# A change to a kernel

A Trainium2 kernel in raw Bass. Each change is traced through the code before it is run; then its result is given, and at the end why.

## The inputs

From the reference program:

~~~python
D_MODEL = 1024
BATCH = 1
SEQ = 256
DEPTH = 1
MEM_LEN = 256
BLOCK = 128
WINDOW = 128
EPS = 1e-6
DA_HEADS = 8
DA_HEAD_DIM = 64
DA_V_DIM = 2 * DA_HEAD_DIM
WA_HEADS = 16
WA_KV_HEADS = 4
WA_HEAD_DIM = 64
XA_HEADS = 4
XA_HEAD_DIM = 256
N_BRANCH = 3
DA_QK_W = DA_HEADS * 2 * DA_HEAD_DIM
DA_V_W = DA_HEADS * DA_V_DIM
WA_Q_W = WA_HEADS * WA_HEAD_DIM
WA_KV_W = WA_KV_HEADS * WA_HEAD_DIM
XA_W = XA_HEADS * XA_HEAD_DIM
GATE_W = N_BRANCH * D_MODEL
IN_WIDTHS = (DA_QK_W, DA_QK_W, DA_V_W, WA_Q_W, WA_KV_W, WA_KV_W, XA_W, GATE_W)
IN_W = sum(IN_WIDTHS)
N_EXPERTS = 16
EC_FACTOR = 2
D_EXPERT = 2048
LAMBDA_STD = 0.1
DEPTH_2 = 2
N_MIXERS = 2
HEAD_DIM = 64
N_HEADS = D_MODEL // HEAD_DIM
MIX_WIDTH = N_HEADS * HEAD_DIM
N_KV_A = max(1, N_HEADS // 8)
N_KV_B = max(1, N_HEADS // 4)
MOBA_BLOCK = 256
MOBA_TOPK = 3
MOBA_Q_CHUNK = 16
ROPE_THETA = 10000.0
NORM_EPS = 1e-5
NEG = -1e30
N_LAYERS_A = (DEPTH_2 + 1) // 2
N_LAYERS_B = DEPTH_2 // 2
DEPTH_3 = 2
D_FF = 2816
def setup_inputs(seed=0):
    out = dict(first_inputs(seed))
    for name, value in second_inputs(seed + 1).items():
        if name != "x":
            out[name + "_2"] = value
    for name, value in third_inputs(seed + 2).items():
        if name != "x":
            out[name + "_3"] = value
    return out
def setup_inputs(seed=0):
    import zlib
    import numpy as np
    out = dict(_drawn_inputs(seed))
    spreads = {}
    factors = {'mem_norm_g': 2.672, 'da_lambda_k2': 4.067}
    for name, (base, spread) in spreads.items():
        noise = np.random.default_rng([zlib.crc32(name.encode()), seed]).standard_normal(out[name].shape)
        drawn = base * np.exp(spread * noise) if base else spread * noise
        out[name] = __import__('jax').numpy.asarray(drawn.astype(out[name].dtype))
    for name, factor in factors.items():
        out[name] = (out[name] * factor).astype(out[name].dtype)
    return out
~~~

## The kernel

This version passes the check below. Parts that the changes do not touch are left out, as marked.

~~~python
from contextlib import ExitStack
import numpy as np
import concourse.bass as bass
from concourse import mybir
F32 = mybir.dt.float32
FR = mybir.dt.float32r
ALU = mybir.AluOpType
ACT = mybir.ActivationFunctionType
AX = mybir.AxisListType
P = 128
T = 256
D = 1024
# ... lines 13 to 21 left out
for _n, _c in (("attn_norm_g", 8), ("mem_norm_g", 8), ("ffn_norm_g", 8), ("final_norm_g", 8), ("norm_g_2", 16),
# ... lines 23 to 27 left out
def const_tables():
    p = np.arange(P)
    q = (np.arange(2)[None, :, None] * P + p[:, None, None]).astype(np.int64)
    k = np.arange(T)[None, None, :]
    dist = np.abs(q - k)
    out = {}
    out["ident"] = np.eye(P)
    out["d1"] = dist.reshape(P, -1)
    out["d2"] = np.where(dist <= 128, dist, 1e32).reshape(P, -1)
    seen = np.r_[0:P, T:2 * T]
    out["ma"] = np.where((q - k >= 0) & (q - k < 128), 0.0, -1e30).reshape(P, -1)[:, seen]
    out["mb"] = np.where(q - k >= 0, 0.0, -1e30).reshape(P, -1)[:, seen]
    inv = np.float32(10000.0) ** (-np.arange(0, 64, 2, dtype=np.float32) / np.float32(64))
    ang = np.arange(T, dtype=np.float32)[None, :] * inv[p % 32][:, None].astype(np.float32)
    out["cos"] = np.cos(ang)
    out["sin"] = np.sin(ang)
    r = np.zeros((P, P))
    for m in range(P):
        if m % 64 < 32:
            r[m + 32, m] = -1.0
        else:
            r[m - 32, m] = 1.0
# ... lines 50 to 55 stand in the diff
    out["upp"] = (t < s) * 1.0
    out["uppi"] = (t <= s) * 1.0
    out["eye64"] = (t == s) * 1.0
    out["ml0"] = ((t // 2 == s // 2) & (t % 2 == 1) & (s % 2 == 0)) * 1.0
    for i, b in enumerate((2, 4, 8, 16, 32)):
        same = (t // (2 * b)) == (s // (2 * b))
        out["mu%d" % (i + 1)] = (same & (t % (2 * b) < b) & (s % (2 * b) >= b)) * 1.0
    out["reset"] = np.tile((np.arange(T) % 64 != 0) * 1.0, (P, 1))
    sel = np.zeros((P, 8, 32))
    selt = np.zeros((P, 8, P))
# ... lines 66 to 71 left out
    return {n: a.astype(np.float32) for n, a in out.items()}
# ... lines 73 to 86 left out
        self.sem, self.n, self.at, self.dry = sem, 0, {}, True
    def inc(self, *names):
        self.n += 1
        for name in names:
            self.mark(name)
        return self.sem, 1
    def mark(self, name):
        assert self.at.setdefault(name, self.n) == self.n, name
    def val(self, name):
        return self, self.at.get(name, 0) if self.dry else self.at[name]
# ... lines 97 to 105 left out
    def new(self, *marks):
        for count, v in marks:
            if v > self.seen.get(count, 0):
                self.seen[count] = v
                yield count.sem, v
class Dry:
# ... lines 112 to 115 left out
    tensor_tensor = tensor_scalar = scalar_tensor_tensor = tensor_copy = reciprocal = tensor_reduce = same
    memset = max = match_replace = tensor_tensor_scan = affine_select = bn_stats = bn_aggr = same
class Ring:
    def __init__(self, *ids):
        self.ids, self.i = ids, 0
    def next(self):
        self.i += 1
        return self.ids[(self.i - 1) % len(self.ids)]
# ... lines 124 to 126 left out
        self.before, self.pair_before = [], None
def weave(a, b, ra=1, rb=1):
    live, at = {0: a, 1: b}, [0, 0]
# ... lines 130 to 136 left out
def run(g):
    for _ in g:
        pass
def F(ap, n=8):
    return ap.rearrange("p (f t) -> p f t", f=n)
# ... lines 142 to 156 left out
class Program:
    def __init__(self, nc, A, out, ctx):
# ... lines 159 to 170 left out
        self.cst, self.vec, self.sm = sb("cst", NCONST), sb("vec", NVEC), sb("sm", 1024)
        self.xw, self.ptw, self.tw = self.U_(41, 3), self.U_(44, 1), self.U_(45, 2)
        self.late = self.U_(40, 3)
        self.ps = ctx.enter_context(nc.psum_tensor("ps", [P, 8, 512], F32))
        self.pe, self.act = Count(sem("tensor_wrote")), Count(sem("scalar_wrote"))
        self.dve, self.pool = Count(sem("vector_wrote")), Count(sem("gpsimd_wrote"))
# ... lines 177 to 179 left out
        self.router_in = Landed(sem("router_landed"))
# ... lines 181 to 184 left out
        sm = self.sm
# ... lines 186 to 189 left out
        self.RSTD, self.SM2 = sm[:, 512:768], sm[:, 768:1024]
        self.IDN = self.C("ident")
# ... lines 192 to 204 left out
    def B(self, i, n=1):
        return self.U_(12 + 2 * i, 2 * n)
# ... lines 207 to 210 left out
    def C(self, name):
        return (self.late if name in LATE else self.cst)[:, COFF[name]:COFF[name] + CT[name]]
    def V(self, name, i=0):
        o = VEC[name][0] + i
        return self.vec[:, o:o + 1]
    def bank(self, name):
        return self.ps[:, self.where.get(name, 0), :]
    def plan(self):
        A = self.A
        self.loads, self.at = [], {}
        slots, rows = list(range(4)), lambda src: src.rearrange("(k p) n -> p k n", p=P)
        count, pairs, in_unit, in_pair, ring, landed = [0], [0], {}, {}, [0, 1], {}
        def add(parts, n=0):
# ... lines 224 to 237 left out
        def columns(name, src, c0, ncols):
# ... lines 239 to 263 left out
        def ffn(name, l, idx):
# ... lines 265 to 353 left out
        before = self.loads[q].pair_before
        at = self.at
# ... lines 356 to 366 left out
    def over(self, stage):
        return [c.val(("over", stage)) for c in (self.pe, self.act, self.dve, self.pool)]
# ... lines 369 to 372 left out
    def sync(self, e):
        S, A = Met(), self.A
        e.dma_start(self.B(0), A["xT"]).then_inc(*self.first_in.one())
        for q in self.order:
            load = self.loads[q]
            if q == self.at["out"]:
                for w in S.new(self.dve.val("lam_sums")):
                    e.wait_ge(*w)
                e.dma_start(self.WR, A["w_router"].rearrange("(k p) n -> p k n", p=P)).then_inc(*self.router_in.one())
# ... lines 382 to 396 left out
            elif q == 3:
                e.dma_start(self.sm[:, 0:16], A["wa_sink"].partition_broadcast(P)).then_inc(*self.rest_in.one())
                e.dma_start(self.sm[:, 16:32], A["sinks_a_2"].partition_broadcast(P)).then_inc(*self.rest_in.one())
# ... lines 400 to 402 left out
        for tt in range(2):
# ... lines 404 to 414 left out
    def a_hi(self, e, i, h):
# ... lines 416 to 419 left out
        e.activation(self.WH[load.pair][:, c], self.base(i)[:, c], ACT.Copy).then_inc(*self.act.inc(("hi", i, h)))
# ... lines 421 to 440 left out
    def take(self, b, name, *freed):
        now = [count.val(event) for count, event in self.bank_free[b]]
        self.bank_free[b] = freed
        self.where[name] = b
        return now
# ... lines 446 to 452 left out
        free = self.take(b, (name, c), *freed(c))
# ... lines 454 to 466 left out
        free = [self.take(ring.next(), (name, c), *freed(c)) for c in range(2)]
# ... lines 468 to 480 left out
    def t_idle(self, e, b, n):
        free = self.take(b, "idle")
        for i in range(n):
            for w in self.Tw.new(*free):
                e.wait_ge(*w)
            e.matmul(self.ps[:, b, 0:T], self.C("ones"), self.cst[:, 0:T], start=True, stop=True)
# ... lines 487 to 525 left out
    def t_wide(self, e, name, c, q, x, ready, ring, freed, first=False, between=None):
        two = self.R_(4 * self.loads[q].pair, 8).rearrange("p (a n) -> p a n", a=2)
        w = [two[:, :, o:o + BIG].rearrange("p a (k n) -> p a k n", k=8) for o in (0, BIG)]
        banks = [ring.next() for _ in range(2)]
        free = [self.take(b, (name, c, tt), *freed(c, tt)) for tt, b in enumerate(banks)]
        order = [(tt, h) for tt in range(2) for h in range(2)] if first else [(tt, h) for h in range(2) for tt in range(2)]
        for n, (tt, h) in enumerate(order):
# ... lines 533 to 545 left out
        n, at = nk // 2, self.at[name]
        free = {(tt, f): self.take(self.QB[tt, f], (name, tt, f), *freed(tt, f)) for tt in range(2) for f in range(2)}
# ... lines 548 to 565 left out
        for tt in range(2):
# ... lines 567 to 569 left out
    def t_bound(self, e, name, tt, whole=False):
# ... lines 571 to 579 left out
    def a_bound(self, e, name, eps, dst=None, ready=(), ahead=None):
        for tt in range(2):
            for w in self.Aw.new(self.dve.val((name, tt, "aggr"))):
                e.wait_ge(*w)
            e.activation(self.RS[:, tt:tt + 1], self.MV[:, 2 * tt + 1:2 * tt + 2], ACT.Sqrt, bias=self.EPS[eps]).then_inc(*self.act.inc((name, tt, "sd")))
            if ahead and tt == 0:
                self.a_upto(e, ahead)
            for f in range(2 if dst is not None else 0):
                for w in self.Aw.new(self.pe.val(("ps", name, "t", tt, f)), *ready):
                    e.wait_ge(*w)
                e.activation(F(dst)[:, 4 * f:4 * f + 4, tt * P:(tt + 1) * P], g4(self.bank((name, "t", tt, f))),
                             ACT.Copy).then_inc(*self.act.inc((name, "h", tt, f)))
    def a_sqrt_table(self, e):
        for w in self.Aw.new(self.dve.val("eps")):
            e.wait_ge(*w)
        e.activation(self.sm[:, 500:501], self.EPS[1e-5], ACT.Sqrt).then_inc(*self.act.inc())
    def v_bound(self, e, name, banks, old, scale, rows, rows_landed, pair, ahead=None):
        dve, X = self.dve, self.X
        g, b = self.U_(rows, 2)[:, 0:1024], self.U_(rows, 2)[:, 1024:2048]
        stats = self.sm[:, 400:424].rearrange("p (t c s) -> p t c s", t=2, c=2)
        for tt in range(2):
# ... lines 601 to 618 left out
            for f in range(2):
# ... lines 620 to 622 left out
                e.scalar_tensor_tensor(out=X[:, tt, c], in0=X[:, tt, c], scalar=mv[:, 0:1], in1=g[:, c], op0=ALU.subtract,
                                       op1=ALU.mult).then_inc(*dve.inc(n("gained", f)))
                if f == 0:
                    for w in self.Vw.new(self.act.val(n("sd"))):
                        e.wait_ge(*w)
                    e.reciprocal(r, r).then_inc(*dve.inc(n("rstd")))
# ... lines 629 to 651 left out
    def v_proj(self, e, name, n, evacuate=None):
        for c in range(n):
            self.v_ahead(e, self.at[name] + c)
            yield
            if evacuate:
                evacuate(e, name, c)
            yield
    def a_copy(self, dst, scale=None):
        def evacuate(e, name, c):
# ... lines 661 to 663 left out
            e.activation(dst[:, 2 * c:2 * c + 2, :], it(self.bank((name, c))), ACT.Copy, **kw).then_inc(*self.act.inc(("out", name, c)))
        return evacuate
    def halves_of(self, c):
        for tt in range(2 if c % 2 else 0):
            yield c // 2, tt, slice(c // 2 * 512, c // 2 * 512 + 512)
    def a_copy_rows(self, dst):
        def evacuate(e, name, load):
            for c, tt, v in self.halves_of(load):
                for w in self.Aw.new(self.pe.val(("ps", name, c, tt))):
                    e.wait_ge(*w)
                e.activation(dst[:, tt, v], self.bank((name, c, tt)), ACT.Copy).then_inc(*self.act.inc(("out", name, c, tt)))
# ... lines 675 to 677 left out
    def a_copy_tm(self, dst, n=256):
        def evacuate(e, name, c):
            for w in self.Aw.new(self.pe.val(("ps", name, c))):
                e.wait_ge(*w)
            e.activation(dst[:, :, c * 256:c * 256 + n], tm(self.bank((name, c))[:, 0:2 * n]),
                         ACT.Copy).then_inc(*self.act.inc(("out", name, c)))
# ... lines 684 to 688 left out
    def t_rms(self, e, name, tmp, ring, fs=range(8), first=True, last=True):
        if first:
            self.rms_free = self.take(ring.next(), name, (self.act, (name, "sd")))
        for n, f in enumerate(fs):
            for w in self.Tw.new(*self.rms_free, self.act.val((name, "sq", f // 2))):
                e.wait_ge(*w)
            m = e.matmul(self.bank(name)[:, 0:T], self.C("ones"), F(tmp)[:, f, :], start=first and n == 0, stop=last and n == len(fs) - 1,
                         skip_group_check=True)
        if last:
            m.then_inc(*self.pe.inc(("ps", name)))
# ... lines 699 to 708 left out
    def a_normed(self, e, name, dst, pair, fs=range(8), ready=()):
        for f in fs:
            for w in self.Aw.new(self.dve.val((name, "o", f)), *ready):
                e.wait_ge(*w)
            e.activation(F(pair[0])[:, f, :], F(dst)[:, f, :], ACT.Copy).then_inc(*self.act.inc((name, "h", f)))
    def a_sd(self, e, name, eps):
        for w in self.Aw.new(self.pe.val(("ps", name)), self.dve.val("eps")):
            e.wait_ge(*w)
        e.activation(self.RSTD, self.bank(name)[:, 0:T], ACT.Sqrt, bias=self.EPS[eps]).then_inc(*self.act.inc((name, "sd")))
    def v_rstd(self, e, name):
        for w in self.Vw.new(self.act.val((name, "sd"))):
            e.wait_ge(*w)
        e.reciprocal(self.RSTD, self.RSTD).then_inc(*self.dve.inc((name, "rstd")))
    def v_normed(self, e, name, src, dst, gain, pair=None, dst_ready=()):
        for f in range(10):
            if f < 8:
                for w in self.Vw.new(self.dve.val((name, "rstd")), *dst_ready):
                    e.wait_ge(*w)
                e.scalar_tensor_tensor(out=F(dst)[:, f, :], in0=F(src)[:, f, :], scalar=self.V(*gain(f)), in1=self.RSTD,
                                       op0=ALU.mult, op1=ALU.mult).then_inc(*self.dve.inc((name, "o", f)))
            if f >= 2 and pair:
                g = f - 2
                for w in self.Vw.new(self.dve.val((name, "o", g)), self.act.val((name, "h", g))):
                    e.wait_ge(*w)
                e.tensor_tensor(F(pair[1])[:, g, :], F(dst)[:, g, :], f_(F(pair[0])[:, g, :]),
                                ALU.subtract).then_inc(*self.dve.inc((name, "l", g)))
            yield
    def a_split(self, e, name, src, pair, ready, fs=range(8), scale=1.0):
        for f in fs:
            for w in self.Aw.new(*ready(f)):
                e.wait_ge(*w)
            e.activation(F(pair[0])[:, f, :], F(src)[:, f, :], ACT.Copy, scale=scale).then_inc(*self.act.inc((name, "h", f)))
    def v_split(self, e, name, src, pair, fs=range(8), scale=1.0):
        for f in fs:
# ... lines 743 to 748 left out
            else:
                e.scalar_tensor_tensor(out=lo, in0=s, scalar=scale, in1=hi, op0=ALU.mult, op1=ALU.subtract).then_inc(*done)
    def t_to_tm(self, e, name, src, ring, ready, act_alone=False):
        for tt in range(2):
            for h in range(2):
                b = ring.next()
                free = self.take(b, (name, tt, h), ((self.dve if h and not act_alone else self.act), ("out", name, tt, h)))
                for i in range(4):
                    f = 4 * h + i
                    for w in self.Tw.new(*free, *ready):
                        e.wait_ge(*w)
                    m = e.transpose(self.ps[:, b, i * P:(i + 1) * P], src[:, f, tt * P:(tt + 1) * P], self.IDN)
                m.then_inc(*self.pe.inc(("ps", name, tt, h)))
    def a_to_tm(self, e, name, dst, hs=(0,)):
        for tt in range(2):
            for h in hs:
                for w in self.Aw.new(self.pe.val(("ps", name, tt, h))):
                    e.wait_ge(*w)
                e.activation(dst[:, tt, 512 * h:512 * h + 512], self.bank((name, tt, h)), ACT.Copy).then_inc(*self.act.inc(("out", name, tt, h)))
    def v_to_tm(self, e, name, dst):
        for tt in range(2):
# ... lines 770 to 790 left out
        at = self.rows_of(causal)
# ... lines 792 to 825 left out
    def a_attention(self, e, name, n, sink, maps, out, causal=False):
        at = self.rows_of(causal)
        def places(i):
            for m in range(maps):
                for w in self.Aw.new(self.pe.val(("ps", name, "pt", i, m)), *([self.pe.val(("ps", name, "v", i - 1))] if i else [])):
                    e.wait_ge(*w)
                e.activation(self.PT()[:, m, 0:at[1].stop], self.ps[:, 4 + m, 0:at[1].stop], ACT.Copy).then_inc(*self.act.inc((name, "p", i, m)))
        for i in range(n):
# ... lines 834 to 838 left out
            for g in range(4):
# ... lines 840 to 842 left out
                e.activation(d, d, ACT.Exp, bias=st[:, g:g + 1],
                             accum_out=st[:, 4 + g:5 + g]).then_inc(*self.act.inc((name, "e", i, g)))
            if sink:
                for w in self.Aw.new(self.dve.val((name, "sink", i))):
                    e.wait_ge(*w)
                e.activation(st[:, 12:16], st[:, 12:16], ACT.Exp).then_inc(*self.act.inc((name, "e", i, 4)))
# ... lines 849 to 857 left out
    def v_attention(self, e, name, n, bias, sink=None, lam=None, causal=False):
        dve, at = self.dve, self.rows_of(causal)
        def normed(i):
# ... lines 861 to 869 left out
            e.reciprocal(r, s).then_inc(*dve.inc((name, "r", i)))
# ... lines 871 to 887 left out
        for i in range(n):
# ... lines 889 to 909 left out
            if causal:
                n2 = nm.rearrange("p (m q) -> p m q", m=2)
                for qt in range(2):
                    e.tensor_reduce(n2[:, :, qt], X[:, :, at[qt]], AX.X, ALU.max, negate=True).then_inc(*dve.inc(*(done if qt else ())))
            else:
                e.tensor_reduce(nm, X.rearrange("p m (q k) -> p (m q) k", q=2), AX.X, ALU.max, negate=True).then_inc(*dve.inc(*done))
# ... lines 916 to 954 left out
    def a_pv_pair(self, name, dst):
        def out(e, i):
            for w in self.Aw.new(self.pe.val(("ps", name, "v", i))):
                e.wait_ge(*w)
            e.activation(dst(i), self.bank((name, "v", i))[:, 0:T], ACT.Copy).then_inc(*self.act.inc((name, "o", i)))
        return out
    def mix_places(self):
        B, R = self.B, self.R
# ... lines 963 to 970 left out
    def t_mix(self, e):
        DB, KB, OB = Ring(0, 1), Ring(2, 3, 4, 5, 6, 7, 0, 1), Ring(6, 7)
# ... lines 973 to 1056 left out
    def a_mix(self, e):
# ... lines 1058 to 1072 left out
        e.activation(self.LV[:, 2:4], self.LV[:, 0:2], ACT.Exp).then_inc(*act.inc("lam_exp"))
# ... lines 1074 to 1085 left out
        def da_out(e, i):
            for w in self.Aw.new(self.pe.val(("ps", "da", "v", i)), self.dve.val(("mem", "o", 7))):
                e.wait_ge(*w)
            e.activation(tm(self.odt)[:, :, i * P:(i + 1) * P], tm(self.bank(("da", "v", i))[:, 0:T]),
                         ACT.Copy).then_inc(*act.inc(("da", "o", i)))
# ... lines 1091 to 1103 left out
        def oda_split(js):
            for j in js:
                for w in self.Aw.new(self.pe.val(("ps", "oda", j))):
                    e.wait_ge(*w)
                e.activation(F(self.op[0])[:, 2 * j:2 * j + 2, :], it(self.bank(("oda", j))), ACT.Copy,
                             scale=self.SUBG).then_inc(*act.inc(("oda", "h", 2 * j), ("oda", "h", 2 * j + 1)))
        def gate(dst, ready=()):
            def evacuate(e, name, load):
                for c, tt, v in self.halves_of(load):
                    for w in self.Aw.new(self.pe.val(("ps", name, c, tt)), *ready):
                        e.wait_ge(*w)
                    e.activation(tm(dst)[:, tt, v], self.bank((name, c, tt)), ACT.Tanh, scale=0.5).then_inc(*act.inc(("out", name, c, tt)))
# ... lines 1116 to 1131 left out
        def xa_out(e, i):
            for m in range(2):
# ... lines 1134 to 1136 left out
                e.activation(F(self.xaq)[:, f:f + 2, :], it(self.bank(("xa", "v", i, m))), ACT.Copy).then_inc(*act.inc(("xa", "o", i, m)))
# ... lines 1138 to 1143 left out
        def merged_hi(js):
            for j in js:
                for w in self.Aw.new(self.pe.val(("ps", "merged", j))):
                    e.wait_ge(*w)
                e.activation(F(self.mgp[0])[:, 2 * j:2 * j + 2, :], it(self.bank(("merged", j))), ACT.Copy,
                             scale=0.5).then_inc(*act.inc(("merged", "h", 2 * j), ("merged", "h", 2 * j + 1)))
# ... lines 1150 to 1156 left out
    def v_mix(self, e):
# ... lines 1158 to 1176 left out
        e.tensor_reduce(LV[:, 0:2], lt, AX.X, ALU.add).then_inc(*dve.inc("lam_sums"))
        run(daq)
# ... lines 1179 to 1184 left out
        e.tensor_scalar(LV[:, 6:7], self.V("da_subln_g"), 1.0 - LAM_INIT, None, ALU.mult).then_inc(*dve.inc("subg"))
        next(dak)
        self.v_rstd(e, "mem")
        mem = self.v_normed(e, "mem", self.B(2), self.B(8), lambda f: ("mem_norm_g", f), self.pr(6, 7),
# ... lines 1189 to 1195 left out
        run(mem)
        run(self.v_proj(e, "dav", 4))
        self.end(dve, "da_in")
        def dense_a():
            for name, n in (("mk", 4), ("mv", 4), ("waq", 4), ("wak", 2), ("wav", 1), ("xaq", 4)):
                yield from self.v_proj(e, name, n)
        weave(self.v_attention(e, "da", 8, lambda i: [(self.C("d1"), -(2.0 ** (-(i + 1))))], lam=self.NLAM), dense_a(), 26, 39)
# ... lines 1203 to 1206 left out
        e.tensor_reduce(r16, self.B(4).rearrange("p (a e) -> p a e", e=P), AX.X, ALU.add).then_inc(*dve.inc("oda_sums"))
# ... lines 1208 to 1210 left out
        def oda_rstd():
            for w in self.Vw.new(self.act.val("oda_sd")):
                e.wait_ge(*w)
            e.reciprocal(r16, r16).then_inc(*dve.inc("oda_r"))
        def oda_scaled(tt):
            o8 = slice(8 * tt, 8 * tt + 8)
            for w in self.Vw.new(dve.val("oda_r")):
                e.wait_ge(*w)
            e.tensor_tensor(o16[:, o8, :], o16[:, o8, :], r16[:, o8].unsqueeze(2).broadcast_to((P, 8, P)),
# ... lines 1220 to 1236 left out
        def dense_b():
            for n, step in enumerate(self.v_proj(e, "gate0", 4)):
# ... lines 1239 to 1246 left out
            yield from self.v_proj(e, "da_o", 4, branch(self.B(5), "gate0", False))
            yield from self.v_proj(e, "gate1", 4)
        def wa_bias(i):
            return [(self.C("d2"), -float(np.exp2(np.float32(-8.0) * np.float32(h + 1) / np.float32(16)))) for h in (2 * i, 2 * i + 1)]
# ... lines 1251 to 1253 left out
        def dense_c():
            yield from self.v_proj(e, "gate2", 4)
            yield from self.v_proj(e, "wa_o", 4, branch(self.B(2), "gate1", True))
# ... lines 1257 to 1265 left out
                                       op1=ALU.subtract).then_inc(*dve.inc(("merged", "l", 2 * j), ("merged", "l", 2 * j + 1)))
        xa_o = self.v_proj(e, "xa_o", 4, branch(self.B(7), "gate2", True))
        for step in range(7):
            next(xa_o)
        merged_lo((0, 1))
        run(xa_o)
# ... lines 1272 to 1278 stand in the diff
            d = X[:, 2 * c:2 * c + 2, :]
            for w in self.Vw.new(self.pe.val(("ps", name, c))):
                e.wait_ge(*w)
            e.tensor_tensor(d, it(self.bank((name, c))), d, ALU.add).then_inc(*self.dve.inc(("out", name, c)))
        return evacuate
    def g_mix(self, e):
# ... lines 1285 to 1295 left out
        add("wa_o", self.B(2))
        self.end(self.pool, "xo_in")
        add("xa_o", self.B(7))
        for stage in ("merged", "mix"):
            self.end(self.pool, stage)
    def moe_places(self):
        B, SM2 = self.B, self.SM2
# ... lines 1303 to 1309 stand in the diff
        self.XE = B(3).rearrange("p (g d c) -> p g d c", g=2, d=8)
        self.AT_ = [B(4)[:, o:o + 512] for o in (0, 512)]
        self.YE = [B(4)[:, o:o + 512] for o in (1024, 1536)]
        self.ES = [self.tw[:, o:o + 512] for o in (1024, 1536)]
        self.WR = self.sm[:, 32:160].rearrange("p (k n) -> p k n", k=8)
# ... lines 1315 to 1338 stand in the diff
            for w in self.Tw.new(*free, dve.val("affinity")):
# ... lines 1340 to 1347 stand in the diff
        for tt in range(2):
            for w in self.Tw.new(*free, dve.val("pos")):
                e.wait_ge(*w)
            t = e.transpose(ps[:, b, tt * 16:tt * 16 + 16], pos[:, tt * P:(tt + 1) * P], self.IDN[0:16, 0:16])
        t.then_inc(*pe.inc(("ps", "posT")))
        self.t_idle(e, empty, 1)
        def gather(g):
            for half in range(2):
                b = TB.next()
                free = self.take(b, ("xe", g, half), ((act if half else dve), ("xe", g, half)))
                for i in range(4):
                    d = 4 * half + i
                    o = d // 2 * 2 * P + d % 2
                    for tt in range(2):
                        for w in self.Tw.new(*free, act.val(("out", "h2", 1, 1)), dve.val(("onehot", 1 if g else 0))):
                            e.wait_ge(*w)
                        t = e.matmul(ps[:, b, i * P:(i + 1) * P], self.H2T[:, tt, o:o + 2 * P - 1:2],
# ... lines 1365 to 1367 left out
        for x in range(16):
# ... lines 1369 to 1387 left out
            for tt in range(2):
                for w in self.Tw.new(*free, dve.val(("weights", x))):
                    e.wait_ge(*w)
                t = e.transpose(ps[:, b, tt * P:(tt + 1) * P], self.GW[x % 2][:, tt * P:(tt + 1) * P], self.IDN)
# ... lines 1392 to 1395 left out
            for i in range(4):
                for w in self.Tw.new(*free, dve.val(("moe prod", x))):
                    e.wait_ge(*w)
                t = e.transpose(ps[:, b, i * P:(i + 1) * P], S1[:, i:i + 4 * P - 3:4], self.IDN)
# ... lines 1400 to 1422 left out
                                     self.GT[x % 2][64 * c:64 * c + 64, :], start=True, stop=True)
                        if i:
                            t.then_inc(*pe.inc(("ps", "moe%d" % x, 2 * c + j)))
        self.end(pe, "moe")
    def a_moe(self, e):
        pe, act = self.pe, self.act
        self.a_sqrt_table(e)
# ... lines 1430 to 1439 stand in the diff
            e.activation(self.XE[:, g % 2, 4:8, :], g4(self.bank(("xe", g, 1))), ACT.Copy).then_inc(*act.inc(("xe", g, 1)))
        gather(0)
        for x in range(16):
            S1 = self.ES[x % 2]
            for w in self.Aw.new(pe.val(("ps", "gate_up", x)), *([pe.val(("ps", "prodT", x - 2))] if x > 1 else [])):
                e.wait_ge(*w)
            e.activation(S1, self.bank(("gate", x)), ACT.Silu).then_inc(*act.inc(("moe silu", x)))
            if x % 4 == 1 and x < 12:
                gather(x // 4 + 1)
            for w in self.Aw.new(pe.val(("ps", "y", x)), *([pe.val(("ps", "moe%d" % (x - 2), 3))] if x > 1 else [])):
                e.wait_ge(*w)
            e.activation(self.YE[x % 2], self.bank(("y", x)), ACT.Copy).then_inc(*act.inc(("ye", x)))
        self.a_sqrt_table(e)
        self.a_ahead(e, self.at["k0"] - 1)
# ... lines 1454 to 1476 stand in the diff
            e.wait_ge(*w)
        e.tensor_tensor(lg, l2, self.lsum.unsqueeze(2).broadcast_to((P, 2, 16)), ALU.mult).then_inc(*dve.inc("affinity"))
        cur, nxt, msk, pos = (self.B(4)[0:16, i * T:(i + 1) * T] for i in range(4))
        m8, ones = self.SM2[0:16, 72:80], self.B(4)[0:16, 4 * T:5 * T]
        e.memset(ones, 1.0).then_inc(*dve.inc("ones_row"))
        for w in self.Vw.new(pe.val(("ps", "affT"))):
# ... lines 1483 to 1502 left out
        posT = l2.rearrange("p t e -> p (t e)")
# ... lines 1504 to 1508 left out
        for n, x in enumerate((slice(0, 4), slice(4, 16))):
            m = x.stop - x.start
            e.tensor_tensor(self.OH.rearrange("p (t x j) -> p t x j", t=2, x=16)[:, :, x, :], l2[:, :, x].unsqueeze(3).broadcast_to((P, 2, m, 32)),
                            self.C("iota32").unsqueeze(1).unsqueeze(1).broadcast_to((P, 2, m, 32)),
# ... lines 1513 to 1518 left out
        residual = self.v_residual(F(self.x))
        picked = self.OH.rearrange("p (t c) -> p t c", t=2)
        for x in range(16):
# ... lines 1522 to 1524 left out
            e.tensor_tensor(GW.rearrange("p (t r c) -> p t r c", t=2, r=4), picked[:, :, 32 * x:32 * x + 32].unsqueeze(2).broadcast_to((P, 2, 4, 32)),
                            lg[:, :, x:x + 1].unsqueeze(3).broadcast_to((P, 2, 4, 32)), ALU.mult).then_inc(*dve.inc(("weights", x)))
# ... lines 1527 to 1538 left out
            for j in (0, 2, 1, 3):
                residual(e, "moe%d" % x, j)
# ... lines 1541 to 1549 left out
    def t_second(self, e):
        DB, KB, OB, RB = Ring(0, 1), Ring(*range(8)), Ring(6, 7), Ring(4, 5)
        dve, H = self.dve, self.H
        self.t_idle(e, 2, 6)
        self.t_rms(e, "final1", self.B(9), KB, (0, 1, 4, 5, 2, 3, 6, 7))
        self.t_idle(e, 2, 8)
        self.t_rms(e, "norm20", self.B(9), KB)
        self.t_idle(e, 2, 8)
        def rope(name, dst, j, free_of, ready):
# ... lines 1559 to 1562 left out
            e.matmul(self.ps[:, b, :], self.C("rot"), dst[:, 2 * j:2 * j + 2, :], start=True,
                     stop=True).then_inc(*self.pe.inc(("ps", name, "rot", j)))
        for l in range(2):
            nkv, n = (2, 4)[l], "%d" % l
            kd, vt, norm = self.kd(nkv), self.vt(nkv), "norm2" + n
            run(self.t_proj(e, "k" + n, nkv // 2, H, self.halves(norm), DB, self.by_act("k" + n)))
            run(self.t_proj_tm(e, "v" + n, 64 * nkv, H, self.halves(norm), DB, self.by_act("v" + n)))
# ... lines 1570 to 1595 left out
            empty = self.where["o" + n, 0]
# ... lines 1597 to 1600 left out
    def a_second(self, e):
# ... lines 1602 to 1608 left out
        for l in range(2):
# ... lines 1610 to 1624 left out
            def tanh_z(e, name, c):
                for w in self.Aw.new(self.pe.val(("ps", name, c))):
                    e.wait_ge(*w)
                e.activation(F(self.zb)[:, 2 * c:2 * c + 2, :], it(self.bank((name, c))), ACT.Tanh, scale=0.5).then_inc(*self.act.inc(("tanh", name, c)))
# ... lines 1629 to 1648 left out
    def v_second(self, e):
# ... lines 1650 to 1654 left out
        def rope(name, dst, j):
# ... lines 1656 to 1661 left out
            e.tensor_tensor(d, d, self.C("cos").unsqueeze(1).broadcast_to((P, 2, T)), ALU.mult).then_inc(*dve.inc((name, "rcos", j)))
# ... lines 1663 to 1718 left out
    def third_places(self):
        B, sm = self.B, self.sm
        self.X, self.x3 = tm(B(2)), B(0)
# ... lines 1722 to 1751 left out
    def a_ffn(self, e, name):
# ... lines 1753 to 1755 left out
        def rounded(c):
            for w in self.Aw.new(self.pe.val(("ps", name, "t", c)), *self.over(name + ".in")):
                e.wait_ge(*w)
            e.activation(hi[:, 2 * c:2 * c + 2, :], it(self.bank((name, "t", c))), ACT.Copy).then_inc(*act.inc((name, "h", c)))
# ... lines 1760 to 1807 left out
        for tt, n in enumerate((7, 10)):
# ... lines 1809 to 1831 left out
        X, out = self.X, self.down_banks
# ... lines 1833 to 1890 left out
    def t_sgu(self, e, between):
        FB = self.FB
# ... lines 1893 to 1898 left out
        def spatial(j):
# ... lines 1900 to 1908 left out
            t.then_inc(*self.pe.inc(("ps", "mix", j)))
# ... lines 1910 to 1916 left out
    def a_sgu(self, e):
# ... lines 1918 to 1928 left out
        def gelu(e, name, c):
            for i in range(2):
                for w in self.Aw.new(self.pe.val(("ps", name, c))):
                    e.wait_ge(*w)
                e.activation(self.u[:, 2 * c + i, :], it(self.bank((name, c)))[:, i, :], ACT.Gelu,
                             bias=self.V("sgu_b_in_3", 2 * c + i)).then_inc(*act.inc(*([("gelu_u", c)] if i else [])))
        def norm():
# ... lines 1936 to 1939 left out
            e.activation(self.SM2[:, 52:54], self.mvv[:, :, 1], ACT.Sqrt, bias=self.EPS[1e-5]).then_inc(*act.inc("v_sd"))
            yield
        def dense_u():
            n = 0
            for _ in self.a_proj(e, "sgu.u", 8, gelu):
                n += 1
                if n > 8:
# ... lines 1947 to 1949 left out
                    e.activation(uh[:, 2 * j:2 * j + 2, :], it(self.sgu_tmp[j % 2]),
                                 ACT.Copy).then_inc(*act.inc(("mixed", "h", 2 * j), ("mixed", "h", 2 * j + 1)))
# ... lines 1952 to 1956 left out
    def v_sgu(self, e):
# ... lines 1958 to 1960 left out
        row, g, b = (self.U_(u, 2) for u in (30, 26, 28))
# ... lines 1962 to 1978 left out
        def norm():
# ... lines 1980 to 1987 left out
            e.reciprocal(rs, rs).then_inc(*dve.inc("v_rstd"))
# ... lines 1989 to 2002 left out
        def spatial(j):
# ... lines 2004 to 2007 left out
            e.tensor_tensor(tmp.rearrange("p (i c t) -> p i c t", i=2, c=2), self.bank(("mix", j)).rearrange("p (i c t) -> p i c t", i=2, c=2),
                            self.bsp[:, v, :].unsqueeze(2).broadcast_to((P, 2, 2, P)), ALU.add).then_inc(*dve.inc(("mix", j)))
# ... lines 2010 to 2026 left out
        U_, B = self.U_, self.B
# ... lines 2028 to 2064 left out
        for tt in tts:
# ... lines 2066 to 2077 left out
    def t_rwkv(self, e):
        FB, KB = self.FB, Ring(*range(8))
        pe, act, dve, pool, ps = self.pe, self.act, self.dve, self.pool, self.ps
# ... lines 2081 to 2087 left out
        free = self.take(b, "zw", (act, "z2"))
# ... lines 2089 to 2121 left out
        free = [w for j in range(4) for w in self.take(4 + j, ("kk", j), (dve, ("kk", j)))]
# ... lines 2123 to 2143 left out
        for tt in range(2):
# ... lines 2145 to 2156 left out
        for tt in range(2):
# ... lines 2158 to 2243 left out
        changes(tok(self.Btm), ch(self.W2), [act.val(("W2", 0, 1)), dve.val(("W2", 1, 1))], False).then_inc(*pe.inc(("ps", "C", 0)))
        free = []
        for tt in range(2):
# ... lines 2247 to 2270 left out
        for c in (1, 2):
# ... lines 2272 to 2277 left out
            t.then_inc(*pe.inc(("ps", "C", c)))
# ... lines 2279 to 2285 left out
        for tt in range(2):
# ... lines 2287 to 2309 left out
    def a_rwkv(self, e):
# ... lines 2311 to 2314 left out
        def rounded(name, src, hi, ready):
            for f in range(8):
                for w in self.Aw.new(dve.val((name, "o", f)), *ready):
                    e.wait_ge(*w)
                e.activation(F(hi)[:, f, :], F(src)[:, f, :], ACT.Copy).then_inc(*act.inc((name, "h", f)))
        def out(name, c, dst):
            for w in self.Aw.new(pe.val(("ps", name, c))):
                e.wait_ge(*w)
            e.activation(F(dst)[:, 2 * c:2 * c + 2, :], it(self.bank((name, c))), ACT.Copy).then_inc(*act.inc(("out", name, c)))
        def k_out(c):
            for i in range(2):
                for w in self.Aw.new(pe.val(("ps", "rwkv.k", c))):
                    e.wait_ge(*w)
                e.activation(F(KK)[:, 2 * c + i, :], self.bank(("rwkv.k", c))[:, i * T:(i + 1) * T], ACT.Copy,
                             scale=self.V("rwkv_k_k_3", 2 * c + i)).then_inc(*act.inc(("kk0", 2 * c + i)))
            out("rwkv.k", c, K_)
        def sigmoids(n, dst):
            for j in range(4):
                for i in range(2):
                    for w in self.Aw.new(pe.val(("ps", n, j))):
                        e.wait_ge(*w)
                    e.activation(F(dst)[:, 2 * j + i, :], self.bank((n, j))[:, i * T:(i + 1) * T], ACT.Sigmoid,
                                 bias=self.V("rwkv_%s0_3" % n, 2 * j + i)).then_inc(*act.inc(*([(n, j)] if i else [])))
# ... lines 2338 to 2351 left out
        e.activation(self.zw[64:P, :], z[64:P, 0:T], ACT.Copy).then_inc(*act.inc("z2"))
# ... lines 2353 to 2368 left out
        for f in range(8):
# ... lines 2370 to 2372 left out
            e.activation(d, d, ACT.Copy, scale=self.V("rwkv_k_a_3", f)).then_inc(*act.inc(("ka", f)))
# ... lines 2374 to 2381 left out
        e.activation(self.S2, self.S1, ACT.Exp, scale=-DECAY).then_inc(*act.inc("grow"))
# ... lines 2383 to 2385 left out
        e.activation(later(self.SB, slice(1, 64)), later(self.S1, slice(0, 63)), ACT.Exp, scale=DECAY).then_inc(*act.inc("decay_before"))
        for w in self.Aw.new(act.val("decay_before")):
            e.wait_ge(*w)
        e.activation(self.S1, self.S1, ACT.Exp, scale=DECAY).then_inc(*act.inc("decay"))
        def v_out(c):
            for w in self.Aw.new(pe.val(("ps", "rwkv.v", c)), *([pe.val("r_done")] if c == 0 else [])):
                e.wait_ge(*w)
            e.activation(tm(self.VV)[:, :, c * 256:c * 256 + 256], tm(self.bank(("rwkv.v", c))), ACT.Copy).then_inc(*act.inc(("out", "rwkv.v", c)))
# ... lines 2394 to 2398 left out
        for tt in range(2):
            for c in range(2):
                for w in self.Aw.new(pe.val(("ps", "g", tt, c))):
                    e.wait_ge(*w)
                e.activation(tm(self.G_)[:, tt, c * 512:c * 512 + 512], self.bank(("g", tt, c)), ACT.Copy).then_inc(*act.inc(("g", tt, c)))
        def cells(name, dst, ready, tts=(0, 1)):
            for tt in tts:
                for j in range(2):
                    for w in self.Aw.new(pe.val(("ps", *name, tt, j)), *ready):
                        e.wait_ge(*w)
                    e.activation(self.cell(dst, tt, j), self.bank((*name, tt, j)).rearrange("p (a s) -> p a s", a=8),
                                 ACT.Copy).then_inc(*act.inc((*name, tt, j)))
        def to_g(lev):
            for tt in range(2):
                for h in range(2):
# ... lines 2414 to 2416 left out
                    e.activation(self.G4[:, o:o + 512], self.bank(("Gt", lev, tt, h)), ACT.Copy).then_inc(*act.inc(("G", lev, tt, h)))
        for tt in range(2):
            for h in range(2):
                for w in self.Aw.new(pe.val(("ps", "NT", tt, h))):
                    e.wait_ge(*w)
                e.activation(self.heads(self.NT, tt, h), self.bank(("NT", tt, h)).rearrange("p (m q) -> p m q", m=4),
                             ACT.Copy).then_inc(*act.inc(("NT", tt, h)))
        for tt in range(2):
            for w in self.Aw.new(pe.val(("ps", "a_tm", tt, 0)), dve.val("k_ready")):
                e.wait_ge(*w)
            e.activation(self.Atm[:, tt * 1024:tt * 1024 + 512], self.bank(("a_tm", tt, 0)), ACT.Copy).then_inc(*act.inc(("a_tm", tt, 0)))
# ... lines 2428 to 2441 left out
        for tt in range(2):
# ... lines 2443 to 2450 left out
            e.activation(r, r, ACT.Sqrt, scale=1.0 / 64, bias=self.EPS[64e-5]).then_inc(*act.inc(("gn", tt, "sd")))
# ... lines 2452 to 2455 left out
            for f in range(2):
                for w in self.Aw.new(pe.val(("ps", "gated", "t", tt, f)), pe.val(("ps", "ry", 1))):
                    e.wait_ge(*w)
                e.activation(F(self.gp[0])[:, 4 * f:4 * f + 4, tt * P:(tt + 1) * P], g4(self.bank(("gated", "t", tt, f))),
                             ACT.Copy).then_inc(*act.inc(("gated", "h", tt, f)))
            self.a_upto(e, o0 + 3)
    def v_rwkv(self, e):
# ... lines 2463 to 2466 left out
        XX, X = F(self.XX), F(self.x3)
# ... lines 2468 to 2512 left out
        for f in range(8):
# ... lines 2514 to 2516 left out
            e.tensor_tensor_scan(s, self.C("reset"), s, 0.0, ALU.mult, ALU.add).then_inc(*dve.inc(("sum", f)))
# ... lines 2518 to 2526 left out
        e.reciprocal(self.nrm, self.nrm).then_inc(*dve.inc("knorm"))
# ... lines 2528 to 2572 left out
        e.tensor_reduce(self.vmean, v3, AX.X, ALU.add).then_inc(*dve.inc("v_sums"))
# ... lines 2574 to 2578 left out
        e.tensor_tensor(v3, v3, self.vmean.unsqueeze(2).broadcast_to((P, 32, 64)), ALU.subtract).then_inc(*dve.inc("v_centred"))
        bank3 = lambda b: b.rearrange("p (i s) -> p i s", i=8)
        bc = lambda n, m: self.C(n).unsqueeze(1).broadcast_to((P, m, 64))
        def masked(name, mask, dst, done, ready):
            for tt in range(2):
                for h in range(2):
                    for w in self.Vw.new(pe.val(("ps", name, tt, h)), *ready):
                        e.wait_ge(*w)
                    four = lambda v: v.rearrange("p m (a s) -> p m a s", a=2)
                    e.tensor_tensor(four(self.heads(dst, tt, h)), four(self.bank((name, tt, h)).rearrange("p (m q) -> p m q", m=4)),
                                    self.C(mask).unsqueeze(1).unsqueeze(1).broadcast_to((P, 4, 2, 64)), ALU.mult).then_inc(*dve.inc((done, tt, h)))
        masked("N", "ml0", self.T_, "N", [pe.val("v_done")])
        for tt in range(2):
# ... lines 2592 to 2595 left out
        for tt in range(2):
# ... lines 2597 to 2600 left out
        for tt in range(2):
# ... lines 2602 to 2611 left out
                    e.tensor_tensor(o, o, bank3(self.bank(("T", lev, tt, j))), ALU.add).then_inc(*dve.inc(*([("T", lev, tt)] if j else [])))
# ... lines 2613 to 2646 left out
            e.tensor_tensor(bank3(self.St[c + 1]), bank3(self.bank(("C", c))), self.PC[:, :, c:c + 1].broadcast_to((P, 8, 64)),
                            ALU.mult).then_inc(*dve.inc(("S", c + 1)))
# ... lines 2649 to 2658 left out
        def group_norm(tt):
# ... lines 2660 to 2667 left out
            for h in range(2):
                for w in self.Vw.new(act.val(n("sq", h))):
                    e.wait_ge(*w)
                e.tensor_reduce(r.rearrange("p (i h) -> p h i", h=2)[:, h, :], sq[:, h, :, :], AX.X, ALU.add).then_inc(*dve.inc(*([n("sums")] if h else [])))
            for w in self.Vw.new(act.val(n("sd"))):
                e.wait_ge(*w)
            e.reciprocal(r, r).then_inc(*dve.inc(n("rstd")))
# ... lines 2675 to 2677 left out
            e.tensor_tensor(heads, heads, r.unsqueeze(2).broadcast_to((P, 16, 64)), ALU.mult).then_inc(*dve.inc(n("normed")))
# ... lines 2679 to 2681 left out
        for tt in range(2):
# ... lines 2683 to 2710 left out
        VG, row = tm(self.rkk), lambda v: v.unsqueeze(1).broadcast_to((P, 2, 1024))
# ... lines 2712 to 2732 left out
        self.Tw, self.Aw, self.Vw, self.Gw = Met(), Met(), Met(), Met()
# ... lines 2734 to 2778 left out
    I = {n: np.asarray(a) for n, a in inputs.items()}
# ... lines 2780 to 2812 left out
~~~

## The check

Each version is built for the chip and then run in the instruction-level simulator with its race detector on. The run must end, and the outputs must be finite and agree with the reference within bounds. A version can fail by a data race, a semaphore race, a deadlock, NaN or inf, wrong values, a read of memory that it has not written, or a refusal by the build. The simulator fills memory that was never written with NaN and refuses most reads of bytes that still belong to an earlier tile.

## Change 1, to the kernel above

~~~diff
--- before.py
+++ after.py
@@ -50,6 +50,7 @@
     out["rot"] = r
     out["ones"] = np.full((P, P), 1.0 / 1024)
     out["iota32"] = np.tile(np.arange(32), (P, 1))
+    out["four"] = p[:, None] % 32 == np.arange(16)[None, :]
     tt = p % 64
     s = np.arange(64)[None, :]
     t = tt[:, None]
@@ -1272,7 +1273,14 @@
         self.end(dve, "merged")
         self.v_ahead(e, self.at["out"])
         merged_lo((2, 3))
-        run(self.v_proj(e, "out", 4, self.v_residual(F(self.x))))
+        residual = self.v_residual(F(self.x))
+        def gained(e, name, c):
+            residual(e, name, c)
+            for f in (2 * c, 2 * c + 1):
+                for w in self.Vw.new(dve.val(("out", name, c))):
+                    e.wait_ge(*w)
+                e.tensor_scalar(F(self.h2)[:, f, :], F(self.x)[:, f, :], self.V("ffn_norm_g", f), None, ALU.mult).then_inc(*dve.inc(("ffn", "o", f)))
+        run(self.v_proj(e, "out", 4, gained))
         self.end(dve, "mix")
     def v_residual(self, X):
         def evacuate(e, name, c):
@@ -1303,7 +1311,8 @@
         self.h2, self.H2T = B(1), tm(self.U_(44, 2))
         self.lg = SM2[:, 0:32].rearrange("p (t e) -> p t e", t=2)
         self.lmax, self.lsum = SM2[:, 32:34], SM2[:, 34:36]
-        self.lgT = B(5)[0:16, 0:T]
+        self.lgT = B(5)[:, 0:T]
+        self.SCF = self.sm[:, 350:352]
         self.l2 = SM2[:, 36:68].rearrange("p (t e) -> p t e", t=2)
         self.OH, self.GW = B(5)[:, 0:1024], [B(5)[:, o:o + 256] for o in (1024, 1280)]
         self.GT = [B(5)[:, o:o + T] for o in (1536, 1792)]
@@ -1315,24 +1324,31 @@
     def t_moe(self, e):
         KB, EB, TB = Ring(*range(8)), Ring(0, 1, 2, 3), Ring(4, 5, 6, 7)
         pe, act, dve, ps = self.pe, self.act, self.dve, self.ps
-        self.t_idle(e, 7, 2)
-        self.t_rms(e, "ffn", self.B(4), KB, (6, 7), first=False)
-        self.t_idle(e, 7, 6)
         b = KB.next()
         free = self.take(b, "logitsT", (dve, "logitsT"))
-        for k in range(8):
-            for w in self.Tw.new(*free, dve.val(("ffn", "o", k)), (self.router_in, 16)):
-                e.wait_ge(*w)
-            t = e.matmul(ps[0:16, b, 0:T], self.WR[:, k, :], F(self.h2)[:, k, :], start=k == 0, stop=k == 7)
+        for r in range(2):
+            for j in range(4):
+                k = 4 * r + j
+                for w in self.Tw.new(*free, dve.val(("ffn", "o", k)), (self.router_in, 16)):
+                    e.wait_ge(*w)
+                t = e.matmul(ps[32 * j:32 * j + 16, b, 0:T], self.WR[:, k, :], F(self.h2)[:, k, :], start=r == 0, stop=r == 1)
         t.then_inc(*pe.inc(("ps", "logitsT")))
+        self.t_rms(e, "ffn", self.B(4), KB, (6, 7), first=False)
         empty, b = b, KB.next()
-        free = self.take(b, "logits", (dve, "logits"))
+        free = self.take(b, "logits", (act, "exp_logits"))
         for tt in range(2):
             for w in self.Tw.new(*free, dve.val("logitsT")):
                 e.wait_ge(*w)
-            t = e.transpose(ps[:, b, tt * 16:tt * 16 + 16], self.lgT[:, tt * P:(tt + 1) * P], self.IDN[0:16, 0:16])
+            t = e.matmul(ps[:, b, tt * 16:tt * 16 + 16], self.lgT[:, tt * P:(tt + 1) * P], self.C("four"), start=True, stop=True)
         t.then_inc(*pe.inc(("ps", "logits")))
-        self.t_idle(e, empty, 3)
+        b = KB.next()
+        free = self.take(b, "columns", (dve, "columns"))
+        for tt in range(2):
+            for w in self.Tw.new(*free, act.val(("ffn", "sd"))):
+                e.wait_ge(*w)
+            t = e.transpose(ps[:, b, 16 * tt:16 * tt + 16], self.RSTD[0:16, tt * P:(tt + 1) * P], self.IDN[0:16, 0:16])
+        t.then_inc(*pe.inc(("ps", "columns")))
+        self.t_to_tm(e, "h2", F(self.h2), Ring(*[(b + i) % 8 for i in range(2, 6)]), [dve.val(("ffn", "o", 7))], True)
         b = KB.next()
         free = self.take(b, "affT", (dve, "aff"))
         for tt in range(2):
@@ -1340,8 +1356,7 @@
                 e.wait_ge(*w)
             t = e.transpose(ps[0:16, b, tt * P:(tt + 1) * P], self.lg[:, tt, :], self.IDN)
         t.then_inc(*pe.inc(("ps", "affT")))
-        self.t_to_tm(e, "h2", F(self.h2), Ring(*[(b + i) % 8 for i in range(1, 5)]), [dve.val(("ffn", "o", 7))], True)
-        self.t_idle(e, empty, 10)
+        self.t_idle(e, empty, 16)
         b = Ring(*[(b + i) % 8 for i in range(5, 6)]).next()
         free = self.take(b, "posT", (dve, "posT"))
         pos = self.B(4)[0:16, 3 * T:4 * T]
@@ -1430,10 +1445,18 @@
         self.a_square(e, "ffn", self.x, self.B(4), 3, [self.dve.val(("out", "out", 3))])
         self.a_sd(e, "ffn", 1e-6)
         e.activation(self.LV[:, 7:8], self.LV[:, 0:1], ACT.Exp).then_inc(*act.inc())
-        for w in self.Aw.new(self.dve.val("logits")):
-            e.wait_ge(*w)
-        e.activation(self.l2, self.lg, ACT.Exp).then_inc(*act.inc("exp_logits"))
-        self.a_to_tm(e, "h2", self.H2T, (0, 1))
+        logits = self.bank("logits")[:, 0:32].rearrange("p (t e) -> p t e", t=2)
+        for tt in range(2):
+            for w in self.Aw.new(self.dve.val("logits")):
+                e.wait_ge(*w)
+            e.activation(self.l2[:, tt, :], logits[:, tt, :], ACT.Exp, bias=self.lmax[:, tt:tt + 1], scale=self.SCF[:, tt:tt + 1],
+                         accum_out=self.lsum[:, tt:tt + 1]).then_inc(*act.inc(*(["exp_logits"] if tt else [])))
+        for tt in range(2):
+            for h in range(2):
+                for w in self.Aw.new(pe.val(("ps", "h2", tt, h))):
+                    e.wait_ge(*w)
+                e.activation(self.H2T[:, tt, 512 * h:512 * h + 512], self.bank(("h2", tt, h)), ACT.Copy,
+                             scale=self.SCF[:, tt:tt + 1]).then_inc(*act.inc(("out", "h2", tt, h)))
         def gather(g):
             for w in self.Aw.new(pe.val(("ps", "xe", g, 1))):
                 e.wait_ge(*w)
@@ -1454,23 +1477,21 @@
         self.end(act, "moe")
     def v_moe(self, e):
         pe, act, dve = self.pe, self.act, self.dve
-        self.v_rstd(e, "ffn")
-        run(self.v_normed(e, "ffn", self.x, self.h2, lambda f: ("ffn_norm_g", f), dst_ready=self.over("mix")))
         for w in self.Vw.new(pe.val(("ps", "logitsT"))):
             e.wait_ge(*w)
-        e.tensor_copy(self.lgT, self.bank("logitsT")[0:16, 0:T]).then_inc(*dve.inc("logitsT"))
+        e.tensor_copy(self.lgT, self.bank("logitsT")[:, 0:T]).then_inc(*dve.inc("logitsT"))
         lg, l2 = self.lg, self.l2
         logits = self.bank("logits")[:, 0:32].rearrange("p (t e) -> p t e", t=2)
         for w in self.Vw.new(pe.val(("ps", "logits"))):
             e.wait_ge(*w)
         e.tensor_reduce(self.lmax, logits, AX.X, ALU.max, negate=True).then_inc(*dve.inc("lmax"))
-        for w in self.Vw.new(dve.val("lmax")):
-            e.wait_ge(*w)
-        e.tensor_tensor(lg, logits, self.lmax.unsqueeze(2).broadcast_to((P, 2, 16)), ALU.add).then_inc(*dve.inc("logits"))
+        for w in self.Vw.new(pe.val(("ps", "columns"))):
+            e.wait_ge(*w)
+        e.reciprocal(self.SCF.unsqueeze(2), self.bank("columns")[:, 0:32].rearrange("p (t c) -> p t c", t=2)[:, :, 0:1]).then_inc(*dve.inc("columns"))
+        for w in self.Vw.new(dve.val("lmax"), dve.val("columns")):
+            e.wait_ge(*w)
+        e.tensor_tensor(self.lmax, self.lmax, self.SCF, ALU.mult).then_inc(*dve.inc("logits"))
         for w in self.Vw.new(act.val("exp_logits")):
-            e.wait_ge(*w)
-        e.tensor_reduce(self.lsum, l2, AX.X, ALU.add).then_inc(*dve.inc("lsum"))
-        for w in self.Vw.new(dve.val("lsum")):
             e.wait_ge(*w)
         e.reciprocal(self.lsum, self.lsum).then_inc(*dve.inc("lrec"))
         for w in self.Vw.new(dve.val("lrec")):
~~~

### Trace

1. Hunks in order.
   - Constants: adds "four", 128 x 16.
   - `v_mix`: `gained` writes `self.h2` (B(1)) per out chunk and marks `("ffn","o",f)`.
   - `moe_places`: `lgT` grows to 128 partitions of B(5); `SCF` is `sm[:, 350:352]`.
   - `t_moe`: logits go to four quadrants of one bank, the rms tail moves behind them, two fold matmuls replace two transposes, "columns" is new, "h2" moves ahead of "affT", and the idles change.
   - `a_moe`: Exp reads PSUM with bias, scale and `accum_out`; the H2T copies are scaled.
   - `v_moe`: `v_rstd` and `v_normed` for "ffn" go, with the wait `self.over("mix")`; "columns" and a `lmax` product come.

2. Arithmetic. Before, h2 was x * gain / sd. Now `gained` leaves out 1/sd, which depends on the token only. Logits are linear in h2, so exp(SCF*l - SCF*max l) equals the old value, since SCF > 0. `lmax` is negated by the reduce, then multiplied by `SCF`, which gives the right bias. H2T has tokens on partitions, so `scale=self.SCF[:, tt:tt + 1]` is the right operand. With `v_rstd` gone, RSTD still holds sd when PE transposes it. The ones matmul makes all its rows equal, and `reciprocal` of column 0 of each 16 gives 1/sd. The values agree.

3. Quadrants. For r=0, k=0..3 go to partitions 0, 32, 64, 96 with `start=True`; for r=1, k=4..7 go to the same places with `stop=True`. Does the second start clear the first group's bits? The Trainium skill's PSUM page states that on trn2 a zero region is the bank times the 32-partition quadrants written, and that groups in different quadrants of one bank are independent. M=16 stays inside one quadrant each time. Quadrant j thus holds W_j*h_j + W_(j+4)*h_(j+4). The four starts are legal column positions. Only the last matmul increments; the TensorE page has matmuls complete in program order, so the count covers all eight.

4. Unwritten rows. `tensor_copy(self.lgT, self.bank("logitsT")[:, 0:T])` also reads partitions 16-31, 48-63, 80-95 and 112-127. Are they NaN? The bank is 0, the first of `Ring(*range(8))`. The mix used it for full-height matmuls (its DB is `Ring(0, 1)`), and start clears bits, not data, so old finite values remain. "four" is 1 only where p % 32 equals a column in 0..15, so those rows multiply by zero. Finite times zero adds nothing. Each column e picks rows e, 32+e, 64+e, 96+e: the right sum over k.

5. The fold. `matmul(ps[:, b, tt*16:tt*16+16], lgT[:, tt*P:(tt+1)*P], C("four"), start=True, stop=True)`: K=128, M=128, N=16. The second start clears the bank's bits but leaves the data of columns 0..15, and nothing accumulates there. DVE wrote all 128 rows of `lgT` before `dve.val("logitsT")`. The allocation of "four" in `cst` is in lines left out; growth is 64 bytes per partition.

6. Banks. logitsT 0, logits 1, columns 2. The h2 ring is (2+2..2+5) = 4, 5, 6, 7; affT is 3; posT is (3+5)%8 = 0. Is bank 0 free? `t_idle(e, empty, 16)` takes it against `(dve, "logitsT")`, then posT takes it after same-queue writes. The following `t_idle(e, empty, 1)` waits for dve "posT", which needs only the posT transposes already issued. No cycle there. Bank 1 is freed by act "exp_logits", and ACT waits for dve "logits", issued after `lmax` was read, so both readers are covered. Banks 4-7 pass to TB with act ("out","h2",...) as the release, and `a_moe` marks those names.

7. The rms order. ffn accumulation began in the mix and is finished by `t_rms(..., (6, 7), first=False)` after the logits. Could `take(0, "logitsT", ...)` inherit `(act, ("ffn","sd"))`? That would stall PE before the rms tail that sd needs. It happens only if "ffn" sits in bank 0. The old `t_idle(e, 7, 2)` shows it is not in 7; the first call is in left-out lines, so no printed line puts it in 0. Otherwise the chain is clean: DVE "o" depends on the out projection only, logitsT on those and on the router load, rms on ACT's squares, sd on rms, columns on sd.

8. ACT and DVE order. DVE: logitsT copy, lmax, columns reciprocal, product ("logits"). ACT: sd, Exp dummy, wait "logits", Exp twice. Both Exps write `l2` and `lsum`; the second marks "exp_logits", the first still increments, and the ACT queue is FIFO. DVE then reciprocates `lsum` and writes `lg`. affT waits for "affinity", and h2 now precedes it on PE; h2 needs only ("ffn","o",7) and free banks, so that closes. Same-engine hazards are waited: the product waits for "lmax" and "columns", and `gained` waits for ("out", name, c).

9. The removed wait. `dst_ready=self.over("mix")` covered h2 in B(1). Now chunk c=0 writes features 0 and 1 of B(1) after ("ps","out",0) only, while PE still reads the merged pair for c=1..3. Is B(1) part of that pair? `mgp` is assigned in left-out lines. The printed late buffers are B(2), B(5), B(7) for branches and B(4) for squares; none is B(1). Earlier PE readers of B(1) are complete by ("ps","out",0). For `lgT` in B(5), DVE waits for ("ps","logitsT"), behind every out matmul and hence behind the merging. OH overwrites `lgT` only after ("ps","logits").

10. `SCF` at 350:352 lies clear of the printed users of `sm`: 0:160, 400:424, 500, 512 on. Columns 160:350 are partly unseen. The writer precedes both ACT reads through "logits".

11. Weighing. No printed line yields a certain fault. The riskiest new access is the early write of B(1), ordered by residual's `self.pe.val(("ps", name, c))`; the alias of `mgp` and the ffn bank remain unseen. The stale PSUM rows close through the zero rows of "four". The forecast is a pass, with a race on B(1) as the main alternative.

Verdict before the run: it passes the check (chance of passing: 68 in 100).

### Result

The version passed the check. It also gave the right result on a Trainium2 chip.

## Why change 1 passed

A near version failed with a data race:

~~~text
PsumBankConflict: PSUM bank conflict (core 0): PE WRITE(ps) and the earlier PE WRITE(ps) both use PSUM bank 1, partitions 0-31, and nothing orders them: the earlier instruction is PE instruction #2409 and engine PE is only synchronized with PE instructions through #2406. PSUM collision: two Tensor Engine matmuls from different row tiles (stationary operands at SBUF partitions 0 and 32, tiling mode 32x128) write the same PSUM bank quadrant (partitions 0-127 and 0-127) without ordering. The PE array runs different row tiles of one tiling mode concurrently; on trn2 this is NRT error 1004 (PSUM_COLLISION) at 4 or more fp32 columns per matmul and silently wrong sums at 1-2 columns.
[cut]
~~~

From that version to this one:

~~~diff
--- before.py
+++ after.py
@@ -51,4 +51,5 @@
     out["ones"] = np.full((P, P), 1.0 / 1024)
     out["iota32"] = np.tile(np.arange(32), (P, 1))
+    out["four"] = p[:, None] % 32 == np.arange(16)[None, :]
     tt = p % 64
     s = np.arange(64)[None, :]
@@ -1337,9 +1338,7 @@
         free = self.take(b, "logits", (act, "exp_logits"))
         for tt in range(2):
-            for j in range(4):
-                for w in self.Tw.new(*free, dve.val("logitsT")):
-                    e.wait_ge(*w)
-                r = slice(32 * j, 32 * j + 16)
-                t = e.matmul(ps[:, b, tt * 16:tt * 16 + 16], self.lgT[r, tt * P:(tt + 1) * P], self.IDN[r, r], start=j == 0, stop=j == 3)
+            for w in self.Tw.new(*free, dve.val("logitsT")):
+                e.wait_ge(*w)
+            t = e.matmul(ps[:, b, tt * 16:tt * 16 + 16], self.lgT[:, tt * P:(tt + 1) * P], self.C("four"), start=True, stop=True)
         t.then_inc(*pe.inc(("ps", "logits")))
         b = KB.next()
~~~

The easiest place to break is the step that adds the four partial logit blocks, which lie on partitions 0-15, 32-47, 64-79 and 96-111 of `lgT`. The passing version does it with one full-height matmul per token half: `self.lgT[:, tt * P:(tt + 1) * P]` against `self.C("four")`, `start=True, stop=True`. The stationary operand spans all 128 partitions, so the matmuls of both token halves use the same single row tile, and there is no second row tile to collide with it.

The near version looped `for j in range(4)` with `r = slice(32 * j, 32 * j + 16)` and accumulated four matmuls into the same columns of one bank. Their operands start at partitions 0, 32, 64 and 96, hence four row tiles. The message names the pair at 0 and 32, tiling mode 32x128, both writing bank 1, which is the logits bank. The rule is in the message and on the PSUM page: different row tiles of one tiling mode may not write the same quadrant of one bank at the same time, and software must order them.

The earlier logits matmuls are a different case: they use column tiles, `ps[32 * j:32 * j + 16, b, 0:T]`, and each quadrant is its own zero region. The full-height read also takes in rows the matmuls did not write; "four" is zero on those rows, which contributes nothing only while they hold finite values.

The trace in hindsight. The forecast was right. Steps 3 to 5 decided it: column quadrants, zero rows of "four", and the K=128 fold. Step 5 records the full-height shape and the start bits but does not name the row-tile collision that this shape avoids, so the main risk closed only in part. Step 11 instead calls "the early write of B(1)" the riskiest new access, with a race there as the main alternative; the simulator found none.

Step 4 rested on left-out lines for what bank 0 held, step 7 for the bank of "ffn", step 9 for where `mgp` lies, and step 10 for `sm` columns 160:350. The pass settles these for the simulator. The right result on the chip was also run.

To carry over. When partial results on several partition quadrants are summed by TensorE, check whether the matmuls take stationary operands at different start partitions and write one PSUM bank; one full-height matmul with a selection matrix has a single row tile.
